# A change to a kernel

A Trainium2 kernel in raw Bass. Each change is traced through the code before it is run; then its result is given, and at the end why.

## The inputs

From the reference program:

~~~python
D_MODEL = 1024
BATCH = 1
SEQ = 256
DEPTH = 2
GRID_W = 64
CTX_LEN = 256
N_EVEN = (DEPTH + 1) // 2
N_ODD = DEPTH // 2
EPS = 1e-6
A_CH = D_MODEL // 2
CONV_K = 31
B_CH = D_MODEL // 2
B_HEADS = 8
B_HD = B_CH // B_HEADS
CHUNK = 128
IN_E = 2 * A_CH + 2 * B_CH
QK_NOPE = 128
QK_ROPE = 64
V_HD = 128
MLA_HEADS = D_MODEL // V_HD
Q_RANK = 384
KV_RANK = 256
IN_O = Q_RANK + KV_RANK + QK_ROPE
ROPE_AXIS = QK_ROPE // 2
ROPE_FREQS = ROPE_AXIS // 2
ROPE_BASE = 10000.0
Q_BLOCK = 128
ATTN_SCALE = (QK_NOPE + QK_ROPE) ** -0.5
D_FF = 2816
N_EXPERTS = 8
TOP_K = 2
D_EXPERT = 3584
DEPTH_2 = 1
HEAD_DIM = 64
ATTN_SCALE_2 = HEAD_DIM ** -0.5
SWA_HEADS = 8
SWA_KV_HEADS = 2
SWA_WINDOW = 128
SWA_Q = SWA_HEADS * HEAD_DIM
SWA_KV = SWA_KV_HEADS * HEAD_DIM
SSM_WIDTH = 512
SSM_GROUP = 16
SSM_GROUPS = SSM_WIDTH // SSM_GROUP
SSM_STATE = 64
DT_MIN = 0.001
DT_MAX = 0.1
MOBA_HEADS = 8
MOBA_KV_HEADS = 2
MOBA_BLOCK = 256
MOBA_TOPK = 3
MOBA_Q_CHUNK = 64
MOBA_Q = MOBA_HEADS * HEAD_DIM
def setup_inputs(seed=0):
    out = dict(first_inputs(seed))
    for name, value in second_inputs(seed + 1).items():
        if name != "x":
            out[name + "_2"] = value
    return out
def setup_inputs(seed=0):
    import zlib
    import numpy as np
    out = dict(_drawn_inputs(seed))
    spreads = {}
    factors = {'e_conv_b': 8.0,
     'e_ln_a_g': 7.093,
     'e_ln_a_b': 7.167,
     'e_ln_v_g': 8.0,
     'e_ln_v_b': 8.0,
     'e_b_s': 8.0,
     'o_g_q': 8.0,
     'o_g_kv': 8.0,
     'norm_mix_2': 5.911,
     'sinks_2': 77.425,
     'lam_re_2': 64.0,
     'lam_im_2': 37.52,
     'log_step_2': 39.384,
     'b_re_2': 52.28,
     'b_im_2': 53.024,
     'c_re_2': 52.872,
     'c_im_2': 51.68,
     'norm_ffn_2': 8.721,
     'norm_final_2': 22.541}
    for name, (base, spread) in spreads.items():
        noise = np.random.default_rng([zlib.crc32(name.encode()), seed]).standard_normal(out[name].shape)
        drawn = base * np.exp(spread * noise) if base else spread * noise
        out[name] = __import__('jax').numpy.asarray(drawn.astype(out[name].dtype))
    for name, factor in factors.items():
        out[name] = (out[name] * factor).astype(out[name].dtype)
    return out
~~~

## The kernel

This version passes the check below. Parts that the changes do not touch are left out, as marked.

~~~python
from contextlib import ExitStack
from dataclasses import dataclass
import numpy as np
import concourse.bass as bass
from concourse import mybir
F32 = mybir.dt.float32
F32R = mybir.dt.float32r
I32 = mybir.dt.int32
ALU = mybir.AluOpType
ACT = mybir.ActivationFunctionType
AX = mybir.AxisListType.X
P = 128
D = 1024
T = 256
KT = D // P
DEPTH = 2
# ... lines 17 to 24 left out
D_FF = 2816
FT = D_FF // P
N_EXPERTS = 8
# ... lines 28 to 30 left out
N_ITEMS = N_EXPERTS + SPARE
# ... lines 32 to 56 left out
HALVES, UP_HALVES = 42, 28
# ... lines 58 to 141 left out
def before(count, n=len(GROUPS)):
# ... lines 143 to 148 left out
LOOP_TURN = PLACES - TABLE_PLACES
LAST_USE = [max(range(p, STATIC_HALVES, PLACES)) for p in range(PLACES)]
LOOP_ORDER = sorted(range(TABLE_PLACES, PLACES), key=lambda p: LAST_USE[p])
LOOP_PLACES = [LOOP_ORDER[m % LOOP_TURN] for m in range(HALVES)]
# ... lines 153 to 198 left out
FFN_FIRST = 2
# ... lines 200 to 218 left out
PARAM_COLS, N_PARAM = columns([("c", 16), ("norm_g", 32), ("b_ada", 96), ("final_g", 8), ("norm_mix", 8),
# ... lines 220 to 222 left out
                               ("router", KT * N_EXPERTS)])
# ... lines 224 to 226 left out
(N_MIX0, N_FFN0, N_MIX1, N_KV, N_Q, N_MOE, N_MIX2, N_FFN2, N_END2) = range(9)
NORM_BANK = {N_FFN0: 0, N_END2: 0}
FOLDED = {N_FFN0: (4, 1), N_MIX1: (4, 2), N_MOE: (KT - 1, 3), N_MIX2: (KT, 4), N_FFN2: (KT - 1, 5)}
LN_A = "ln_a"
SPREAD = (N_MIX0, LN_A, N_FFN0, N_MIX1, N_END2)
BACK_AT = {LN_A: 2 * P}
def spread_width(n):
    return P if n == LN_A else NORMS[n][1] * T // 4
def spread_bank(n):
    return LNA_BANK if n == LN_A else NORM_BANK.get(n, 7)
def back_bank(n):
    return 0 if n == N_MIX0 else 4
def spread_row(n):
    return 0 if n == LN_A else n % 2
LOGIT_BANK, SUM_BANK, SHIFT_BANK, HTOK_BANK = 0, 2, 3, 4
def tiles_before(n):
    return sum(kt for kt, _, _ in NORMS[:n])
def by_set(n):
    return KT if n > N_MIX1 else 0
def h_before(n):
    return tiles_before(n) + by_set(n)
def scaled_before(n):
    return sum(kt for kt, _, mod in NORMS[:n] if mod) + by_set(n)
X_MIX0, X_FFN0, X_MIX1, X_MOE, X_MIX2, X_FFN2 = (KT * i for i in range(1, 7))
PROJ = ([(C2_A, "feat", 256, ("u", 0)), (C2_A, "feat", 384, ("u", 1)), (C2_A, "feat", 0, ("ka", 0)),
         (C2_B, "feat", 0, ("u", 2)), (C2_B, "feat", 128, ("u", 3)),
         (C2_B, "feat", 256, ("km", 0)), (C2_A, "tok", 128, ("va", 0)), (C2_B, "tok", 384, ("vm", 0))]
        + [(C2_QA + i // 2, "split", P * (i % 2), ("qa", i)) for i in range(4)]
        + [(C2_QM + i // 2, "split", P * (i % 2), ("qm", i)) for i in range(4)]
        + [(C2_GATE + i // 2, "split", 128 * (i % 2), ("gate", i)) for i in range(24)])
CHUNK_ITEMS = [[t for t, p in enumerate(PROJ) if p[0] == c] for c in range(C2_SWA)]
UNSCALED, SUM_AFTER = 5, 2
ROUNDS = 8
U_ITEM = {j: t for t, p in enumerate(PROJ) for j in range(4) if p[3] == ("u", j)}
def proj_bank(t):
    return (6, 0, 1, 2, 3, 7)[t] if t <= UNSCALED else 6 + t % 2
QA_ITEM = {j: t for t, p in enumerate(PROJ) for j in range(4) if p[3] == ("qa", j)}
def round_items(r):
    n = C2_QA + 2 * r
    return CHUNK_ITEMS[n] + CHUNK_ITEMS[n + 1] if r < ROUNDS else []
# ... lines 267 to 277 stand in the diff
def raw_landed(j):
    return 16 * sum(raw_parts(m) for m in range(j % 2, j + 1, 2))
def pre_part(s):
    j, c = divmod(s, 2)
    n = C2_SPLIT[2 * (j // 2)]
    return (n + c if n < C2_OUT else C2_OUT + 2 * c + (n - C2_OUT) // 2), j % 2
def build(nc, A, out):
    with ExitStack() as ctx:
        def sb(name, *shape, dt=F32):
            return ctx.enter_context(nc.sbuf_tensor(name, list(shape), dt))
        def sem(name):
            return ctx.enter_context(nc.semaphore(name))
        s_small_in = sem("small_in")
        s_x_mixer_in = sem("x_mixer_in")
        s_sums_ready = sem("sums_ready")
        s_roots_ready = sem("roots_ready")
        s_lo_ready = sem("lo_ready")
        s_w_in0 = sem("w_in0")
        s_w_in1 = sem("w_in1")
        s_w_in2 = sem("w_in2")
        s_ones_ready = sem("ones_ready")
        s_gate_u_in = sem("gate_u_in")
        s_val_in = sem("val_in")
        s_v_in = sem("v_in")
        s_silu_c = sem("silu_c")
        s_ada_used = sem("ada_used")
        s_ada_row = sem("ada_row")
        s_ada_cols = sem("ada_cols")
        s_mod_ready = sem("mod_ready")
        s_norm_sq = sem("norm_sq")
        s_norm_sum = sem("norm_sum")
        s_norm_std = sem("norm_std")
        s_folded = sem("folded")
        s_put_first = sem("put_first")
        s_norm_scaled = sem("norm_scaled")
        s_h_ready = sem("h_ready")
        s_x_updated = sem("x_updated")
        s_z_ready = sem("z_ready")
        s_tile_hi = sem("tile_hi")
# ... lines 317 to 346 left out
        s_stored1 = sem("stored1")
        s_raw_in0 = sem("raw_in0")
        s_raw_in1 = sem("raw_in1")
        s_pre_hi = sem("pre_hi")
# ... lines 351 to 447 left out
        stored = [s_stored0, s_stored1]
# ... lines 449 to 466 left out
        mod = sb("mod", P, DEPTH, 48, 2)
# ... lines 468 to 493 left out
        def pr(name):
            a, b = PARAM_COLS[name]
            return param[:, a:b]
# ... lines 497 to 506 left out
        with nc.sbuf_tensor("region", [P, REGION], F32) as region:
            pass
        region_r = sb("region_r", P, REGION, dt=F32R)
# ... lines 510 to 553 left out
        pre_hi = [reg_r(25088, 1024), reg_r(27136, 1024)]
# ... lines 555 to 587 left out
        shift_router = reg(28100, KT, N_EXPERTS)
# ... lines 589 to 679 left out
        def _(sp):
# ... lines 681 to 704 left out
                if n >= RING:
                    sp.wait_ge(s_ada_used, n - RING + 1)
                ada(n)
            for q in range(2):
                sp.wait_ge(s_ada_used, N_ADA - RING + q + 1)
                put_in(CH_OUT0 + q, slot(CH_OUT0 + q), cols(A["e_w_out"][0], 512 * q, 512))
            def up(n, c, w1, w3):
                put_in(n, slot(n)[:, :, 0:256], cols(w1, c, 256))
                put_in(n, slot(n)[:, :, 256:512], cols(w3, c, 256))
            def raw_load(j):
                n, half = C2_SPLIT[2 * (j // 2)], j % 2
                if j == 0:
                    sp.wait_ge(s_h_ready, h_before(N_FFN0) + KT)
                if j >= 2:
                    sp.wait_ge(s_pre_lo, 2 * (j - 2) + 2)
                to, done = pre_raw(j), raw_in[j % 2]
                if n < C2_SWA:
                    c = 0 if n == C2_QA else 1280 if n == C2_QM else 2048 + 256 * (n - C2_GATE)
                    sp.dma_start(to.rearrange("p (k n) -> p k n", k=4), cols(A["w_in_2"][0], c, 512, (512 * half, 512 * half + 512))
                                 ).then_inc(done, 16)
                    return
                if n >= C2_OUT:
                    at = 512 * ((n - C2_OUT) // 2) + 256 * half
                    sp.dma_start(to.rearrange("p (k n) -> p k n", k=2), cols(A["w_out_2"][0], 0, D, (at, at + 256))).then_inc(done, 16)
                    return
                w = A[{C2_SWA: "w_o_swa_2", C2_GLU: "w_glu_2", C2_MOBA: "w_o_moba_2", C2_SSM: "w_o_ssm_2"}[n]][0]
                if raw_parts(j) == 1:
                    sp.dma_start(to.rearrange("p (k n) -> p k n", k=2), cols(w, 0, D, (256 * half, 256 * half + 256))).then_inc(done, 16)
                    return
                for group in range(2):
                    rows = w[256 * group + 128 * half:256 * group + 128 * half + 128, :].rearrange("(k p) n -> p k n", p=HEAD)
                    sp.dma_start(to[HEAD * group:HEAD * group + HEAD, :].rearrange("p (k n) -> p k n", k=2), rows).then_inc(done, 16)
            def split_stores(s):
                n, i = pre_part(s)
                to = w_split[C2_SPLIT.index(n)]
                sp.wait_ge(s_pre_hi, s + 1)
                sp.dma_start(to[:, 1024 * i:1024 * i + 1024], pre_hi[s % 2].bitcast(F32)).then_inc(stored[s % 2], 16)
                sp.wait_ge(s_pre_lo, s + 1)
                sp.dma_start(to[:, HALF + 1024 * i:HALF + 1024 * i + 1024], pre_lo[s % 2].bitcast(F32)).then_inc(stored[s % 2], 16)
# ... lines 744 to 756 stand in the diff
                splits_before(used)
                sp.wait_ge(s_ffn_lo, used)
            for q in range(D_FF // 256):
                if q == 0:
                    sp.wait_ge(s_ada_used, N_ADA)
                elif q < RING:
                    sp.wait_ge(s_residual_ready, 4 * q)
                else:
                    ffn_wait(8 * (q - RING + 1))
                up(CH_UP + q, 256 * q, A["e_ffn_w1"][0], A["e_ffn_w3"][0])
            def down_split(q):
                return FU_UP + FU_DOWN * (q // 3) + min(8 * (q % 3 + 1), FT)
            for q in range(6):
                r0 = 1024 * (q % 3)
                r1 = min(r0 + 1024, D_FF)
                n = CH_DOWN + q
                if q < RING:
                    ffn_wait(8 * (D_FF // 256 - RING + q + 1))
                else:
                    ffn_wait(down_split(q - RING))
                put_in(n, slot(n, (r1 - r0) // P, 512), cols(A["e_ffn_w2"][0], 512 * (q // 3), 512, (r0, r1)))
            ffn_wait(down_split(3))
            put_in(CH_KV, slot(CH_KV, KT, 320), cols(A["o_w_in"][0], Q_RANK, KV_RANK + ROPE))
            ffn_wait(down_split(4))
# ... lines 781 to 792 stand in the diff
            put_in(CH_WO + 1, slot(CH_WO + 1), cols(A["o_w_o"][0], 512, 512))
            def half(e, m, p, count):
                if count is not None:
                    sp.wait_ge(s_half_used, count)
                if m < UP_HALVES:
                    block, mat, ks = up_half(m)
                    w = A["o_exp_w3" if mat else "o_exp_w1"][0, e]
                    if p == SPLIT_PLACE:
                        per = len(ks) // 2
                        for i in range(2):
                            sp.dma_start(half_piece(p, i).rearrange("p (k n) -> p k n", k=per),
                                         cols(w, UP_WIDE * block, 2 * sub_block(block), (P * ks[per * i], P * ks[per * i + per - 1] + P))
                                         ).then_inc(place_in[p], 16)
                        return
                    dst = half_place(p).rearrange("p (k n) -> p k n", k=len(ks))
                    src = cols(w, UP_WIDE * block, 2 * sub_block(block), (P * ks[0], P * ks[-1] + P))
                else:
                    at = 256 * (m - UP_HALVES)
                    rows = A["o_exp_w2"][0, e, at:at + 256, :]
                    if p == SPLIT_PLACE:
                        for i in range(2):
                            piece = (rows.rearrange("(p two) n -> p two n", two=2)[:, i, :] if block_of_tile(at // P) < UP_BLOCKS - 1
                                     else rows[P * i:P * i + P, :])
                            sp.dma_start(half_piece(p, i), piece).then_inc(place_in[p], 16)
                        return
                    if block_of_tile(at // P) < UP_BLOCKS - 1:
                        dst = half_place(p)
                        src = rows.rearrange("(p two) n -> p (two n)", two=2)
                    else:
                        dst = half_place(p).rearrange("p (k n) -> p k n", k=2)
                        src = cols(A["o_exp_w2"][0, e], 0, D, (at, at + 256))
                sp.dma_start(dst, src).then_inc(place_in[p], 16)
            first_free = {3: (s_qr_ready, 2), 5: (s_q_ready, MLA_HEADS // 2), 7: (s_wo_ready, 4), 9: (s_wo_ready, 8),
                          SPLIT_PLACE: (s_htok_t, 4)}
            for g, grp in enumerate(GROUPS):
                n0 = before(halves_of, g)
                if g == 1:
                    sp.wait_ge(s_items_ready, 2)
                ids = [0 if grp.first + j == 0 else
                       sp.value_load(item_list[0:1, grp.first + j:grp.first + j + 1], min_val=0, max_val=N_EXPERTS - 1)
# ... lines 833 to 837 left out
            def loop_item(e, i):
                for m in range(HALVES):
                    n = STATIC_HALVES + HALVES * i + m
                    if m >= LOOP_TURN:
                        used = n - LOOP_TURN + 1
                    elif i == 0:
                        used = LAST_USE[LOOP_PLACES[m]] + 1
                    else:
                        used = n - m - HALVES + max(m2 for m2 in range(HALVES) if LOOP_PLACES[m2] == LOOP_PLACES[m]) + 1
                    half(e, m, LOOP_PLACES[m], used)
            n_loop = sp.value_load(item_list[0:1, N_ITEMS:N_ITEMS + 1], min_val=1, max_val=1 + SPARE)
            for i in range(1 + SPARE):
                t = LAST.first + i
                if i == 0:
                    loop_item(sp.value_load(item_list[0:1, t:t + 1], min_val=0, max_val=N_EXPERTS - 1), i)
                    continue
                with sp.If(n_loop > i):
                    loop_item(sp.value_load(item_list[0:1, t:t + 1], min_val=0, max_val=N_EXPERTS - 1), i)
# ... lines 856 to 893 left out
        def _(pe):
# ... lines 895 to 940 left out
            def stay_busy(products, b):
                for _ in range(products):
                    pe.matmul(bank(b), ones[:, :], ident.unsqueeze(1).broadcast_to([P, 4, P]), start=True, stop=True)
# ... lines 944 to 1073 left out
            for c in range(FFN_FIRST):
                ffn_up(c, c)
            with pe.Fori(0, 3) as i:
                for q in range(3):
                    ffn_up(3 * i + FFN_FIRST + q, FFN_FIRST + q)
# ... lines 1079 to 1225 left out
            def token_logits(t, k):
                pe.wait_ge(s_h_ready, h_before(N_MOE) + k + 1)
                return pe.matmul(bank(LOGIT_BANK + t)[:, 0:N_EXPERTS], xg_moe[:, k, t * P:(t + 1) * P],
                                 pr("router").rearrange("p (k e) -> p k e", k=KT)[:, k, :], start=(k == 0), stop=(k == KT - 1))
# ... lines 1230 to 1237 left out
            group(bank(SHIFT_BANK)[:, 0:N_EXPERTS], [(ones[:, :], shift_router[:, k, :]) for k in range(KT)]).then_inc(s_logits_ready, 1)
# ... lines 1239 to 1626 left out
        def _(act):
# ... lines 1628 to 1649 left out
            def shift(n):
                kt, sets, _ = NORMS[n]
                layer, at = norm_place(n)
                for k in range(kt):
                    act.wait_ge(s_norm_scaled, scaled_before(n) + k + 1)
                    for s in range(sets):
                        a = act.activation(H[:, s, k, :], H[:, s, k, :], ACT.Identity, bias=mod[:, layer, at + k, s:s + 1])
# ... lines 1657 to 1664 left out
            act.activation(silu_c[:, :, 0:2], pr("c").rearrange("p (k s) -> p k s", k=KT), ACT.Silu).then_inc(s_silu_c, 1)
            act.activation(scr[:, 0, :], pr("log_step"), ACT.Exp).then_inc(s_ssm_theta, 1)
# ... lines 1667 to 1695 left out
            for k in range(KT):
                for v in range(2):
                    a = act.activation(H_hi[:, v, k, :], H[:, v, k, :], ACT.Identity, bias=mod[:, 0, k, v:v + 1],
# ... lines 1699 to 1741 left out
            for i in range(4):
                act.wait_ge(s_lna_scaled, i + 1)
                act.activation(conv_out[:, i, :], conv_out[:, i, :], ACT.Silu, bias=pr("ln_a_b")[:, i:i + 1],
                               scale=pr("ln_a_g")[:, i:i + 1])
# ... lines 1746 to 1754 left out
            def pre_split(s):
                n, i = pre_part(s)
                act.wait_ge(raw_in[s // 2 % 2], raw_landed(s // 2))
                if s >= 2:
                    act.wait_ge(stored[s % 2], 32 * (s // 2))
                for raw, hi in pre_views(pre_kind(n), s % 2, pre_raw(s // 2), pre_hi[s % 2]):
                    a = act.activation(hi, raw, ACT.Copy)
                a.then_inc(s_pre_hi, 1)
            def ffn_first():
                act.wait_ge(w_in[CH_UP % RING], landed(CH_UP))
                ffn_hi(0, 0, 0)
                ffn_hi(0, 0, 1)
            norm(N_FFN0, X, sq_ffn, updated(0), D, ffn_first)
            ffn_hi(0, 0, 2)
            ffn_hi(0, 0, 3)
            for k in range(KT):
                act.wait_ge(s_norm_scaled, scaled_before(N_FFN0) + k + 1)
                for s in range(2):
                    a = act.activation(f_hi[:, s, k, :], H[:, s, k, :], ACT.Identity, bias=mod[:, 0, 24 + k, s:s + 1])
                a.then_inc(s_tile_hi, 1)
            def ffn_silu(p, ps):
                act.wait_ge(s_ffn_used, pair_used(p))
                act.activation(ffn_s[:, ps % 3, :], bank(2 * (ps % 3)), ACT.Silu).then_inc(s_ffn_silu, 1)
            def ffn_up(c, cs):
                for u in range(0 if cs else 4, 8):
                    ffn_hi(c, cs, u)
                    if u % 4 == 1 and (u > 1 or cs > 0):
                        ffn_silu(2 * c + u // 4 - 1, 2 * cs + u // 4 - 1)
                    if 8 * c + u in PRE_AT:
                        pre_split(PRE_AT.index(8 * c + u))
            for c in range(D_FF // 256):
                act.wait_ge(w_in[(CH_UP + c) % RING], landed(CH_UP + c))
                ffn_up(c, c)
            for half in range(2):
                for k in range(FT):
                    u = FU_UP + FU_DOWN * half + k
                    n = CH_DOWN + 3 * half + k // 8
                    if k % 8 == 0:
                        act.wait_ge(w_in[n % RING], landed(n))
                    act.wait_ge(s_ffn_used, u + 1)
                    act.wait_ge(s_ffn_free, k + 1 + 3)
                    act.activation(g_hi[:, u % SPLIT, :], ffn_h[:, k, :], ACT.Copy)
                    act.activation(fw_hi[:, u % SPLIT, :], down_unit(half, k), ACT.Copy).then_inc(s_ffn_hi, 1)
                    if not half and k == 1:
                        ffn_silu(FT - 1, FT - 1)
                    if u in PRE_AT:
# ... lines 1801 to 1807 stand in the diff
                    act.wait_ge(s_norm_scaled, scaled_before(N_MIX1) + KT * s + k + 1)
                    act.activation(H[:, s, k, :], H[:, s, k, :], ACT.Identity, bias=mod[:, 1, k, s:s + 1]
                                   ).then_inc(s_h_ready, 1)
            def take_latent(dst, src, ready):
                act.wait_ge(s_lat_ready, ready)
                act.activation(dst, src, ACT.Copy).then_inc(s_lat_sb, 1)
            for i in range(2):
                take_latent(q_lat[:, 0, i, :], bank(3 + i)[:, 0:T], i + 1)
            act.wait_ge(w_in[CH_UKV % RING], landed(CH_UKV))
            for i in range(UKV_UNITS):
                k, half = divmod(i, 2)
                act.activation(ukv_hi[k][:, 1024 * half:1024 * half + 1024], ukv_part(i, ring), ACT.Copy).then_inc(s_weights_hi, 1)
            for i in range(2):
                take_latent(kv_lat[:, :, i, :], bank2(i), i + 3)
            norm(N_KV, kv_lat, sq, turned_over, KV_RANK, lambda: take_latent(q_lat[:, 0, 2, :], bank(5)[:, 0:T], 5))
            def split_latents():
                for k in range(2):
                    act.wait_ge(s_h_ready, h_before(N_KV) + k + 1)
                    act.activation(kv_hi[:, :, k, :], kv_lat[:, :, k, :], ACT.Copy).then_inc(s_values_hi, 1)
                take_latent(k_pe, bank2(2), 6)
            norm(N_Q, q_lat, sq, turned_over, Q_RANK, split_latents)
# ... lines 1829 to 1840 stand in the diff
                    if u >= 3:
                        act.wait_ge(s_pt_ready, u - 2)
                    act.activation(probs[:, u % 3, :], bank(S_BANKS[u % 4]), ACT.Exp, bias=neg_max[:, u % 4:u % 4 + 1],
                                   scale=MLA_SCALE, accum_out=row_sum[:, u % 4:u % 4 + 1]).then_inc(s_exp_ready, 1)
                if 2 <= u < UNITS + 2:
                    v = u - 2
                    act.wait_ge(s_pt_ready, v + 1)
                    if v >= 3:
                        act.wait_ge(s_pv_ready, v - 2)
                    act.activation(probsT[:, v % 3, :, :].rearrange("p i q -> p (i q)"), bank(3 + v % 2), ACT.Copy
                                   ).then_inc(s_pt_sb, 1)
                if u >= 3 and (u - 3) % 4 >= 2:
                    h, _ = mla_unit(u - 3)
                    act.wait_ge(s_pv_ready, u - 2)
                    act.activation(o_T[:, h, :], bank(5 + h % 2)[:, 0:T], ACT.Copy).then_inc(s_o_sb, 1)
            act.activation(warm[:, :], ones[:, 0:1], ACT.Sqrt)
            for k in range(KT):
                square(N_MOE, X, sq_moe, updated(X_FFN0), k)
                act.activation(xg_moe[:, k, :], X[:, 0, k, :], ACT.Identity, scale=gain[:, 3, k, 0:1]).then_inc(s_h_ready, 1)
            act.wait_ge(s_norm_sum, N_MOE + 1)
            act.activation(rtok, bank(SUM_BANK)[:, 0:2], ACT.Sqrt, bias=EPS, scale=1.0 / D).then_inc(s_norm_std, 1)
            act.wait_ge(s_norm_scaled, scaled_before(N_MOE) + 1)
            for i in range(4):
                act.wait_ge(s_htok_t, i + 1)
                act.activation(h_tok[:, i // 2, 512 * (i % 2):512 * (i % 2) + 512], bank(HTOK_BANK + i), ACT.Identity,
                               scale=rtok[:, i // 2:i // 2 + 1]).then_inc(s_htok_sb, 1)
            act.wait_ge(s_sums_ready, 3)
            act.activation(g2, gap, ACT.Exp).then_inc(s_gap_exp, 1)
            def tokens(g, grp):
                act.wait_ge(s_gather_ready, g + 1)
                cap, per = grp.cap(), grp.per_bank()
                for k in range(KT):
                    b, at = grp.gathered[k // per], cap * (k % per)
                    a = act.activation(x_full[:, k, 0:cap], psum[:, b, at:at + cap], ACT.Identity, bias=mod[:, 1, 24 + k, 0:1])
                    if k % 2:
                        a.then_inc(s_xg_ready, 1)
            def inner_turned(grp, block, p, ev):
                _, w, _, slot0 = grp.parts()[p]
                c, b = columns_of(block, w) // P, P // w
# ... lines 1880 to 1930 left out
            for i, k in enumerate(TAIL):
                act.wait_ge(s_x_updated, X_MIX1 + i + 1)
                act.activation(sq_both[:, k, 0:T], X[:, 0, k, :], ACT.Square)
                act.activation(sq_both[:, k, T:2 * T], X[:, 0, k, :], ACT.Square, scale=pr("final_g")[:, k:k + 1]).then_inc(s_norm_sq, 1)
# ... lines 1935 to 1947 left out
            def soft(a):
# ... lines 1949 to 1952 left out
                if a < 8:
                    x = act.activation(a_sink[:, a % 2, :], a_neg[:, a % 2, :], ACT.Exp, bias=pr("sinks")[:, head_of(a):head_of(a) + 1])
# ... lines 1955 to 2022 left out
            for k in range(KT):
                square(N_FFN2, X, sq2, updated(X_MOE), k)
                act.activation(n_hi[:, k, :], X[:, 0, k, :], ACT.Identity, scale=pr("norm_ffn")[:, k:k + 1]).then_inc(s_tile_hi, 1)
# ... lines 2026 to 2060 left out
        def _(dve):
# ... lines 2062 to 2104 left out
            def column(name):
                return lambda k, s: pr(name)[:, k:k + 1]
            def add_gated(dst_tile, ready, count, b, layer, at, sets):
                dve.wait_ge(ready, count)
                for s in range(sets):
                    x = X[:, s, dst_tile, :]
                    i = dve.scalar_tensor_tensor(x, bank2(b)[:, s, :], mod[:, layer, at + dst_tile, s:s + 1], x, ALU.mult, ALU.add)
                i.then_inc(s_x_updated, 1)
            def modulation(layer, first, last, gains, turned):
                dve.wait_ge(s_ada_cols, turned)
                b = pr("b_ada")[:, 48 * layer + first:48 * layer + last]
                at = 96 * layer
                dve.tensor_tensor(mod[:, layer, first:last, :],
                                  psum[:, 7, at + 2 * first:at + 2 * last].rearrange("p (v s) -> p v s", s=2),
                                  b.unsqueeze(2).broadcast_to([P, last - first, 2]), ALU.add).then_inc(s_mod_ready, 1)
                dve.drain()
                for w in gains:
                    i = 2 * layer + w
                    g = pr("norm_g")[:, 8 * i:8 * i + 8]
                    dve.scalar_tensor_tensor(gain[:, i, :, :], mod[:, layer, 24 * w + 8:24 * w + 16, :], 1.0,
                                             g.unsqueeze(2).broadcast_to([P, KT, 2]), ALU.add, ALU.mult)
# ... lines 2126 to 2133 left out
            lr, li = pr("lam_re"), pr("lam_im")
# ... lines 2135 to 2187 left out
            for k in range(KT):
                dve.wait_ge(s_tile_hi, k + 1)
                for v in range(2):
                    dve.tensor_scalar(H[:, v, k, :], H[:, v, k, :], gain[:, 0, k, v:v + 1], mod[:, 0, k, v:v + 1], ALU.mult, ALU.add)
# ... lines 2192 to 2194 left out
            taps = pr("conv_w").rearrange("p (i k) -> p i k", i=4)
            conv = [conv_out[:, i, :].rearrange("p (s t) -> p s t", s=2) for i in range(4)]
            def conv_tap(step):
                pair, k = divmod(step, CONV_K)
                for i in (2 * pair, 2 * pair + 1):
                    if k == 0:
                        x = dve.tensor_scalar(conv[i], apad[:, i, :, 0:T], taps[:, i, 0:1], pr("conv_b")[:, i:i + 1], ALU.mult, ALU.add)
# ... lines 2202 to 2233 left out
            dve.tensor_tensor(vln, vln, ln_v_g.unsqueeze(1).broadcast_to([P, 4, 512]), ALU.mult)
            dve.drain()
            dve.tensor_tensor(vln, vln, ln_v_b.unsqueeze(1).broadcast_to([P, 4, 512]), ALU.add).then_inc(s_v_ln, 4)
# ... lines 2237 to 2246 left out
            for j in range(4):
                dve.wait_ge(s_sgu_ready, j + 1)
                dve.tensor_tensor(sig[:, j, :].rearrange("p (n t) -> p n t", n=4), bank(j).rearrange("p (n t) -> p n t", n=4),
                                  b_s[:, j, :].unsqueeze(1).broadcast_to([P, 4, P]), ALU.add)
# ... lines 2251 to 2291 left out
            def pre_split(s):
                n, i = pre_part(s)
                dve.wait_ge(s_pre_hi, s + 1)
                his, los = (pre_views(pre_kind(n), s % 2, pre_raw(s // 2), v[s % 2]) for v in (pre_hi, pre_lo))
                for (raw, hi), (_, lo) in zip(his, los):
                    x = dve.tensor_tensor(lo, raw, hi.bitcast(F32), ALU.subtract)
                x.then_inc(s_pre_lo, 1)
            def ffn_tile_lo(k):
                dve.wait_ge(s_tile_hi, KT + k + 1)
                for s in range(2):
                    x = dve.scalar_tensor_tensor(f_lo[:, s, k, :], H[:, s, k, :], mod[:, 0, 24 + k, s:s + 1],
# ... lines 2303 to 2311 left out
            def ffn_up(c, cs):
                for u in range(0 if cs else 4, 8):
# ... lines 2314 to 2316 left out
                    if 8 * c + u in PRE_AT:
                        pre_split(PRE_AT.index(8 * c + u))
            for c in range(D_FF // 256):
                ffn_up(c, c)
            for half in range(2):
                for k in range(FT):
                    u = FU_UP + FU_DOWN * half + k
                    dve.wait_ge(s_ffn_hi, u + 1)
                    dve.tensor_tensor(g_lo[:, u % SPLIT, :], ffn_h[:, k, :], g_hi[:, u % SPLIT, :].bitcast(F32), ALU.subtract)
                    dve.tensor_tensor(fw_lo[:, u % SPLIT, :], down_unit(half, k), fw_hi[:, u % SPLIT, :].bitcast(F32),
                                      ALU.subtract).then_inc(s_ffn_lo, 1)
                    if not half and k == 1:
                        ffn_product(FT - 1, FT - 1)
                    if u in PRE_AT:
                        pre_split(PRE_AT.index(u))
                    if half and 5 <= k < 9:
                        add_gated(k - 5, s_ffn_used, half_used(0), k - 1, 0, 40, 2)
                    if half and 11 <= k < 14:
                        fold_squares(N_MIX1, sq_ffn, k - 10)
            for i in range(4, KT):
                add_gated(i, s_residual_ready, KT + i - 3, i - 4, 0, 40, 2)
            r = factor(N_MIX1)
            for s in range(2):
                for k in range(KT):
                    scaled(N_MIX1, H[:, s, k, :], X[:, s, k, :], gain[:, 2, k, s:s + 1], r[s]
                                             ).then_inc(s_norm_scaled, 1)
            for i in range(UKV_UNITS):
                dve.wait_ge(s_weights_hi, Z_GROUPS + i + 1)
                k, half = divmod(i, 2)
                dve.tensor_tensor(ukv_part(i, ring_r), ukv_part(i, ring), ukv_hi[k][:, 1024 * half:1024 * half + 1024].bitcast(F32),
                                  ALU.subtract).then_inc(s_weights_lo, 1)
            def latent_low(k):
                dve.wait_ge(s_values_hi, BO_TILES + k + 1)
                dve.tensor_tensor(kv_lo[:, :, k, :], kv_lat[:, :, k, :], kv_hi[:, :, k, :].bitcast(F32), ALU.subtract).then_inc(s_values_lo, 1)
            norm(N_KV, kv_lat, kv_lat, column("g_kv"), s_h_ready, latent_low)
            norm(N_Q, q_lat, q_lat, column("g_q"), s_h_ready)
            cos, sin = cn("cos"), cn("sin")
            dve.wait_ge(s_rot_ready, 1)
            dve.tensor_tensor(rot_t[:, 0, :], psum[:, 7, T:2 * T], sin, ALU.mult)
            dve.tensor_tensor(k_pe[:, 0, :], k_pe[:, 0, :], cos, ALU.mult)
            dve.drain()
            dve.tensor_tensor(k_pe[:, 0, :], k_pe[:, 0, :], rot_t[:, 0, :], ALU.add).then_inc(s_kpe_ready, 1)
            def take_values(i):
# ... lines 2360 to 2365 stand in the diff
                dve.tensor_tensor(rot_t[:, pair, :], bank2(7), sin.unsqueeze(1).broadcast_to([P, 2, T]), ALU.mult)
# ... lines 2367 to 2376 stand in the diff
                    dve.wait_ge(s_s_ready, u + 1)
                    dve.reduce_max(row_max[:, c], bank(S_BANKS[u % 4]), AX)
                    dve.drain()
                    dve.tensor_scalar(neg_max[:, c], row_max[:, c], -MLA_SCALE, None, ALU.mult).then_inc(s_m_ready, 1)
                if u:
                    v = u - 1
                    c = slice(v % 4, v % 4 + 1)
                    dve.wait_ge(s_exp_ready, v + 1)
# ... lines 2385 to 2390 stand in the diff
                    fold_squares(N_MOE, sq_moe, i)
            iota8 = cn("iota8").unsqueeze(1).broadcast_to([P, 2, 8])
            def wide(col):
                return col.unsqueeze(2).broadcast_to([P, 2, 8])
            def choose(values, top, chosen):
                dve.tensor_reduce(top, values, AX, ALU.max)
                dve.drain()
                dve.tensor_tensor(eq8, values, wide(top), ALU.is_equal)
                dve.drain()
                dve.scalar_tensor_tensor(eq8, eq8, -8.0, iota8, ALU.mult, ALU.add)
                dve.drain()
                dve.tensor_reduce(where1, eq8, AX, ALU.min)
                dve.drain()
                dve.tensor_tensor(chosen, iota_back.unsqueeze(1).broadcast_to([P, 2, 8]), wide(where1), ALU.is_equal)
                dve.drain()
            dve.wait_ge(s_logits_ready, 1)
            dve.tensor_copy(shift_logits, bank(SHIFT_BANK)[:, 0:N_EXPERTS])
            dve.wait_ge(s_norm_std, N_MOE + 1)
            dve.reciprocal(rtok, rtok).then_inc(s_norm_scaled, 1)
            dve.drain()
            dve.wait_ge(s_logits_ready, 2)
            for t in range(2):
                dve.scalar_tensor_tensor(logits[:, t, :], bank(LOGIT_BANK + t)[:, 0:N_EXPERTS], rtok[:, t:t + 1], shift_logits,
                                         ALU.mult, ALU.add)
            dve.drain()
            choose(logits, top1, first8)
            dve.scalar_tensor_tensor(work8, first8, -1e30, logits, ALU.mult, ALU.add)
            dve.drain()
            choose(work8, top2, second8)
            dve.tensor_tensor(mask8, first8, second8, ALU.add)
            dve.tensor_tensor(gap, top2, top1, ALU.subtract).then_inc(s_sums_ready, 1)
            dve.drain()
            dve.sem_inc(s_masks_ready, 1)
            dve.wait_ge(s_rank_ready, 1)
            dve.tensor_copy(rank8, bank(SUM_BANK)[:, 0:16].rearrange("p (t e) -> p t e", t=2))
            dve.tensor_copy(load8, bank(SUM_BANK)[:, 16:24])
            dve.drain()
            for t in range(2):
                x = dve.tensor_scalar(pick[:, t, 0:96], cn("iota")[:, 0:96], rank8[:, t, 0:1], mask8[:, t, 0:1], ALU.is_equal, ALU.mult)
# ... lines 2430 to 2443 left out
            def select_put(t, part, width, lowest, rank, gate):
                slots = put[:, t, part, :].rearrange("p (n s) -> p n s", s=width)
                return dve.tensor_scalar(slots, cn("iota")[:, lowest:lowest + width].unsqueeze(1).broadcast_to([P, P // width, width]),
# ... lines 2447 to 2482 left out
            dve.tensor_tensor(pairs8, key8.unsqueeze(1).broadcast_to([P, 8, 8]), key8.unsqueeze(2).broadcast_to([P, 8, 8]), ALU.is_gt)
# ... lines 2484 to 2486 left out
            dve.tensor_tensor(chosen13[:, 0:8, :], slot_place.unsqueeze(2).broadcast_to([P, 8, 8]),
                              place8.unsqueeze(1).broadcast_to([P, 8, 8]), ALU.is_equal)
# ... lines 2489 to 2504 left out
            dve.tensor_tensor(spare16, place16.unsqueeze(1).broadcast_to([P, SPARE, 16]),
                              iota8_row[:, 1:1 + SPARE].unsqueeze(2).broadcast_to([P, SPARE, 16]), ALU.is_equal)
            dve.drain()
            dve.tensor_tensor(spare16, spare16, more16.unsqueeze(1).broadcast_to([P, SPARE, 16]), ALU.mult)
            dve.drain()
            dve.tensor_tensor(chosen13[:, 8:N_ITEMS, :], spare16[:, :, 0:8], spare16[:, :, 8:16], ALU.add)
            by_slot(off5, spare16, off16.unsqueeze(1).broadcast_to([P, SPARE, 16]), spare16b)
            by_slot(ids_f[:, 0:N_ITEMS], chosen13, iota8_row.unsqueeze(1).broadcast_to([P, N_ITEMS, 8]), own13[:, 0:N_ITEMS, :])
# ... lines 2513 to 2516 left out
            for table, own in ((item_rank, rank8), (item_mask, mask8), (item_gate, gate8)):
                by_slot(table[:, :, 0:N_ITEMS], own.unsqueeze(2).broadcast_to([P, 2, N_ITEMS, 8]),
                        chosen13.unsqueeze(1).broadcast_to([P, 2, N_ITEMS, 8]), wide13)
                dve.memset(table[:, :, N_ITEMS], 0.0)
            dve.tensor_tensor(item_rank[:, :, N_EXPERTS:N_ITEMS], item_rank[:, :, N_EXPERTS:N_ITEMS],
                              off5.unsqueeze(1).broadcast_to([P, 2, SPARE]), ALU.subtract)
            dve.drain()
            dve.tensor_scalar(item_rank2, item_rank, float(P), None, ALU.subtract)
            dve.tensor_scalar(sink8, pr("sinks"), 1.0 / SCALE2, None, ALU.mult)
            dve.tensor_tensor(gain12[:, :], pr("final_g"), pr("norm_mix"), ALU.mult)
# ... lines 2527 to 2534 left out
            def add_expert(i, y):
                x = X[:, 0, i, :]
                return dve.scalar_tensor_tensor(x, y, mod[:, 1, 40 + i, 0:1], x, ALU.mult, ALU.add)
# ... lines 2538 to 2599 left out
            for k in range(KT):
                dve.scalar_tensor_tensor(X[:, 0, k, :], X[:, 0, k, :], pr("final_g")[:, k:k + 1], r1, ALU.mult, ALU.mult)
            for j in range(4):
                x = dve.tensor_scalar(diag_d[:, j, :], ident, pr("d_skip")[:, j:j + 1], None, ALU.mult)
# ... lines 2604 to 2610 left out
            def turns(tab, r, chunks):
                t = tab[:, 2 * r:2 * r + 2, :]
                return t.unsqueeze(2).broadcast_to([P, 2, 2, SSM_L]) if chunks else t
# ... lines 2614 to 2630 left out
            def state_scan(r, c):
                at = slice(c * SSM_L, (c + 1) * SSM_L)
                tiles = [(2 * r + i) % 4 for i in range(2)]
                for i in range(2):
                    decay = mag[:, 2 * r + i:2 * r + i + 1].broadcast_to([P, SSM_L])
# ... lines 2636 to 2741 left out
            def ff_tile_lo(k):
                dve.wait_ge(s_tile_hi, 3 * KT + k + 1)
                dve.scalar_tensor_tensor(n_lo[:, k, :], X[:, 0, k, :], pr("norm_ffn")[:, k:k + 1], n_hi[:, k, :].bitcast(F32),
# ... lines 2745 to 2793 left out
        def _(pool):
# ... lines 2795 to 2801 left out
            while n < SSM_L:
                pool.drain()
                ar, ai = rot_re[:, :, 0:n], rot_im[:, :, 0:n]
                br, bi = (t[:, :, n - 1:n].broadcast_to([P, SSM_TILES, n]) for t in (rot_re, rot_im))
# ... lines 2806 to 2825 left out
            fr, fi = (f.unsqueeze(2).broadcast_to([P, SSM_TILES, 16]) for f in (f_re, f_im))
# ... lines 2827 to 2846 left out
            r2 = rstd[:, N_FFN2 % 2, 0:T].unsqueeze(1).broadcast_to([P, 2, T])
# ... lines 2848 to 2855 left out
def constants():
# ... lines 2857 to 2863 left out
    put("iota", np.broadcast_to(np.arange(P, dtype=f), (P, P)))
    put("iota8", np.broadcast_to(np.arange(8, dtype=f), (P, 8)))
# ... lines 2866 to 2881 left out
def pack(v):
# ... lines 2883 to 2891 left out
    cols = {"c": c, "norm_g": tiles(v["norm_g"]), "b_ada": tiles(v["b_ada"]), "final_g": tiles(v["final_g"]),
# ... lines 2893 to 2896 left out
            "sinks": np.broadcast_to(np.asarray(v["sinks_2"])[0], (P, 8)),
            "router": np.asarray(v["o_router"])[0].reshape(KT, P, N_EXPERTS).transpose(1, 0, 2).reshape(P, -1)}
# ... lines 2899 to 2901 left out
    ln = [np.broadcast_to(np.asarray(v[n])[0], (P, 512)) for n in ("e_ln_v_g", "e_ln_v_b")]
# ... lines 2903 to 2924 left out
~~~

## The check

Each version is built for the chip and then run in the instruction-level simulator with its race detector on. The run must end, and the outputs must be finite and agree with the reference within bounds. A version can fail by a data race, a semaphore race, a deadlock, NaN or inf, wrong values, a read of memory that it has not written, or a refusal by the build. The simulator fills memory that was never written with NaN and refuses most reads of bytes that still belong to an earlier tile.

## Change 1, to the kernel above

~~~diff
--- before.py
+++ after.py
@@ -267,11 +267,11 @@
 def head_of(a):
     return 8 * (a // 8) + (a % 8) // 2 + 4 * (a % 2)
 PRE_PARTS = 2 * len(C2_SPLIT)
-PRE_FIRST, PRE_UNITS = (1, 3, 5, 7), ((2, 4, 5, 7), (2, 4, 7), (2, 4, 7))
-PRE_DOWN = ((0, 2, 4, 6, 8, 10, 12, 14, 16, 18, 20), (0, 2, 3, 4, 9, 11, 13, 15, 16, 17))
-PRE_AT = ([6, 7] + [8 + u for u in PRE_FIRST] + [8 * c + u for c in range(FFN_FIRST, D_FF // 256) for u in PRE_UNITS[(c - FFN_FIRST) % 3]]
+PRE_EARLY = 48
+PRE_UNITS = ((2, 4, 7), (2, 4, 5, 7), (2, 4, 7))
+PRE_DOWN = ((1, 4, 7, 10, 13, 16, 19), (1, 4, 7, 9, 11, 14, 17))
+PRE_AT = ([7] + [8 + u for u in PRE_UNITS[0]] + [8 * c + u for c in range(FFN_FIRST, D_FF // 256) for u in PRE_UNITS[(c - FFN_FIRST) % 3]]
           + [FU_UP + FU_DOWN * half + k for half in range(2) for k in PRE_DOWN[half]])
-PRE_AT = PRE_AT[:PRE_PARTS]
 def raw_parts(j):
     n = C2_SPLIT[2 * (j // 2)]
     return 2 if n in (C2_SWA, C2_MOBA) else 1
@@ -744,13 +744,13 @@
             split_done = 0
             def splits_before(used):
                 nonlocal split_done
-                while split_done < PRE_PARTS and PRE_AT[split_done] < used:
+                while split_done < PRE_EARLY and PRE_AT[split_done] < used:
                     s = split_done
                     if s == 0:
                         raw_load(0)
                         raw_load(1)
                     split_stores(s)
-                    if s % 2 and (s + 1) // 2 + 1 < PRE_PARTS // 2:
+                    if s % 2 and (s + 1) // 2 + 1 < PRE_EARLY // 2:
                         raw_load((s + 1) // 2 + 1)
                     split_done += 1
             def ffn_wait(used):
@@ -781,12 +781,17 @@
             put_in(CH_Q, slot(CH_Q, KT, Q_RANK), cols(A["o_w_in"][0], 0, Q_RANK))
             ffn_wait(down_split(5))
             put_in(CH_UKV, slot(CH_UKV, 2, 2048), cols(A["o_w_ukv"][0], 0, 2048))
-            assert split_done == PRE_PARTS
-            for i in range(2):
-                sp.wait_ge(stored[i], 16 * PRE_PARTS)
+            assert split_done == PRE_EARLY
             sp.wait_ge(s_lat_ready, 6)
             for q in range(2):
                 put_in(CH_UQ + q, slot(CH_UQ + q, 3, 768), cols(A["o_w_uq"][0], 768 * q, 768))
+                raw_load(PRE_EARLY // 2 + q)
+            for s in range(PRE_EARLY, PRE_PARTS):
+                split_stores(s)
+                if s % 2 and s < PRE_PARTS - 4:
+                    raw_load((s + 1) // 2 + 1)
+            for i in range(2):
+                sp.wait_ge(stored[i], 16 * PRE_PARTS)
             sp.wait_ge(s_v_ready, 8)
             put_in(CH_WO, slot(CH_WO), cols(A["o_w_o"][0], 0, 512))
             sp.wait_ge(s_q_ready, 2)
@@ -1801,7 +1806,7 @@
                         pre_split(PRE_AT.index(u))
                     if half and 7 <= k < 11:
                         square(N_MIX1, X, sq_ffn, updated(X_MIX0), k - 7)
-            act.wait_ge(stored[1], 16 * PRE_PARTS)
+            act.wait_ge(stored[1], 16 * PRE_EARLY)
             norm(N_MIX1, X, sq_ffn, updated(X_MIX0), D, first=4)
             for s in range(2):
                 for k in range(KT):
@@ -1829,12 +1834,17 @@
             for h in range(MLA_HEADS):
                 act.wait_ge(s_kn_ready, h + 1)
                 act.activation(k_n[:, h, :, :], bank2(h % 4), ACT.Copy).then_inc(s_kn_sb, 1)
+                if h in (2, 6):
+                    pre_split(PRE_EARLY + h // 4)
             for j in range(MLA_HEADS // 2):
                 act.wait_ge(s_q_ready, j + 1)
                 b = 2 * (j % 2)
                 for half in range(2):
                     act.activation(q_n[:, 2 * j + half, :], bank(b + half)[:, 0:T], ACT.Copy)
                 act.activation(q_r[:, j, :], bank(b)[:, T:2 * T], ACT.Copy).then_inc(s_q_sb, 1)
+                pre_split(PRE_EARLY + 2 + j)
+            for s in range(PRE_PARTS - 2, PRE_PARTS):
+                pre_split(s)
             for u in range(UNITS + 3):
                 if u < UNITS:
                     act.wait_ge(s_m_ready, u + 1)
@@ -2360,6 +2370,8 @@
                 dve.wait_ge(s_v_ready, i + 1)
                 dve.tensor_copy(v_tok[:, i // 2, 512 * (i % 2):512 * (i % 2) + 512], bank(4 + i % 3)).then_inc(s_v_sb, 1)
             dve.tensor_scalar(iota_back, cn("iota8"), 8.0, None, ALU.subtract)
+            for s in range(PRE_EARLY, PRE_EARLY + 4):
+                pre_split(s)
             for i in range(2):
                 dve.wait_ge(s_rot_ready, i + 2)
                 pair = slice(2 * i, 2 * i + 2)
@@ -2367,10 +2379,14 @@
                 dve.tensor_tensor(q_r[:, pair, :], q_r[:, pair, :], cos.unsqueeze(1).broadcast_to([P, 2, T]), ALU.mult)
                 dve.drain()
                 dve.tensor_tensor(q_r[:, pair, :], q_r[:, pair, :], rot_t[:, pair, :], ALU.add).then_inc(s_qr_ready, 1)
+                if i == 0:
+                    pre_split(PRE_EARLY + 4)
                 for v in range(2) if i == 0 else range(2, 8):
                     take_values(v)
-            dve.tensor_tensor(shift_router, pr("router").rearrange("p (k e) -> p k e", k=KT),
-                              mod[:, 1, 24:32, 0:1].broadcast_to([P, KT, N_EXPERTS]), ALU.mult)
+                    if v == 4:
+                        pre_split(PRE_EARLY + 5)
+            for s in range(PRE_PARTS - 2, PRE_PARTS):
+                pre_split(s)
             for u in range(UNITS + 1):
                 if u < UNITS:
                     c = slice(u % 4, u % 4 + 1)
@@ -2385,6 +2401,9 @@
                     dve.reciprocal(row_sum[:, c], row_sum[:, c])
                     dve.drain()
                     dve.tensor_scalar(probs[:, v % 3, :], probs[:, v % 3, :], row_sum[:, c], None, ALU.mult).then_inc(s_p_ready, 1)
+            dve.wait_ge(stored[1], 16 * PRE_PARTS)
+            dve.tensor_tensor(shift_router, pr("router").rearrange("p (k e) -> p k e", k=KT),
+                              mod[:, 1, 24:32, 0:1].broadcast_to([P, KT, N_EXPERTS]), ALU.mult)
             for i in range(KT):
                 add_gated(i, s_wo_ready, i + 1, i, 1, 16, 1)
                 if 0 < i < KT - 1:
~~~

### Trace

1. The diff, hunk by hunk.
   - Constants: `PRE_EARLY = 48`, new `PRE_UNITS`, `PRE_DOWN` and `PRE_AT`, and no truncation to `PRE_PARTS`.
   - SP `splits_before`: stops at `PRE_EARLY`, raw loads included.
   - SP after the `CH_UKV` put: raw loads and stores of parts 48 and up are added between the `CH_UQ` and `CH_WO` puts. The `stored` waits move behind them.
   - ACT: the `stored[1]` wait before `norm(N_MIX1...)` drops to `16 * PRE_EARLY`.
   - ACT: `pre_split` is added in the k_n loop, in the q loop and after it.
   - DVE: `pre_split` is added before the rotations, between them, in the value copies and after them.
   - DVE: `shift_router` moves behind the attention units, after a wait on `stored[1]`.

2. Counts. The split set holds 16 QA/QM/gate chunks, two each for SWA, GLU, MOBA and SSM by `n + c`, and four OUT chunks by `C2_OUT + 2 * c + ...`. That is 28, so PRE_PARTS = 56, consistent with the old list: 2 + 4 + 30 + 21 = 57, cut to 56. The new list is 1 + 3 + nine chunks at 4+3+3, 3+... Chunks 2..10 are three periods of 3+4+3 = 10, giving 30. The total is 34 + 7 + 7 = 48 = PRE_EARLY.

3. Are all 48 handled by `assert split_done == PRE_EARLY`? The last entry is second-half k = 17, and `down_split(5)` ends at k = 22 of that half. The entries rise: 7, 10, 12, 15, 18, and so on. The assertion holds.

4. Early handshake, first trips. Part 0 is at unit 7. The SP wait for used = 8 issues raw 0 and 1, then store 0. ACT part 2 at unit 12 needs `stored[0] >= 32`, which is store 0. Part 3 at unit 15 needs `stored[1] >= 32`, which is store 1 in the window to 16. Part 4 at unit 18 needs raw 2, issued after store 1, whose wait is pre_lo 2. No cycle appears. In the down phase, k = 1, 4, 7 fall in the first window and behave alike. ACT's `u in range(4, 8)` for c = 0 contains 7, so part 0 is executed by both ACT and DVE.

5. Raw loads. Early stores issue raw up to 23, since s = 45 gives 24, which fails `< 24` only after s = 43 gave 23. Late code issues 24 and 25. Then s = 49 gives 26, s = 51 gives 27, and s = 53 fails `s < 52`. Raws 0..27 are each loaded once. `raw_load(24)` waits for pre_lo 46 and `raw_load(25)` for 48, both reached early. Raw 26 waits for 50 and raw 27 for 52.

6. Which parts run late? ACT runs 48 at h = 2, 49 at h = 6, 50..53 for j = 0..3, then 54 and 55. DVE runs 48..51, 52 after the first rotation, 53 at v = 4, then 54 and 55. Both run ascending and complete, so `s_pre_hi` and `s_pre_lo` reach 56.

7. Can ACT and DVE block each other? ACT part 48 needs raw 24, which SP issues after lat_ready 6, already signalled by PE for the `k_pe` copy before. It also needs `stored[0] >= 768`, which is 24 stores of 32. ACT part 50 needs `stored[0] >= 800`, that is DVE's part 48, run with no intervening wait. ACT part 51 follows `s_q_sb` 2, and DVE waits for it ahead of rot_ready 2. The rotation of pair 0 reads q_r 0 and 1, so it already needed that ACT point.

8. DVE part 52 stands before `take_values(0)` and waits for ACT j = 2, thus q_ready 3. Could PE need values 0 or 1 taken before producing q 2? Values use banks 4 + i % 3, so values 0, 1, 2 fit in 4, 5, 6 without a copy. Value 3 is the first to reuse bank 4. PE's ordering of value 3 against q 2 is in left-out lines, so a cycle is possible only if value 3 precedes q 2. The printed DVE order takes just two values before the second rotation and shows no such cycle.

9. DVE part 53 waits for ACT j = 3, which rot_ready 3 already implies up to `s_q_sb` 4. ACT part 53 needs `stored[1] >= 832`, which is store 51, and raw 26. ACT part 54 needs raw 27, issued after store 51, and `stored[0] >= 864`, store 52. Part 55 needs store 53, hence DVE at v = 4. ACT's units need DVE's `s_m_ready`, produced after all values anyway, so holding ACT there adds no cycle.

10. SP: stores 48..55 now precede the `CH_WO` put. That weight is used after attention, and none of the splits depends on it. The two waits for 896 are 28 stores of 32 each, an exact total. Completion increments are full 16s, and both semaphores are read only where every earlier store of that parity is demanded. Two stores of one part share a semaphore, but each wait is for the whole 32, so partial fills cannot satisfy it.

11. Memory. `pre_hi[1]` is region 27136..28160, and `shift_router` is 28100..28164, so they overlap. The old place of the write would now race with stores of odd parts. The new `stored[1] >= 896` demands every odd hi and lo store before the write. Even-part buffers at 25088 lie elsewhere, and the later `CH_WO` put, which `s_wo_ready` needs, waits on both semaphores. Overlaps of the pre buffers with the MLA buffers lie in left-out lines. ACT's weakened wait of 768 covers all odd early stores.

12. `shift_router` reader. PE's shift group reads it. DVE writes it before `add_gated(..., 1, 16, 1)` increments `s_x_updated`. ACT's `xg_moe` copies wait for those updates before `s_h_ready`, and `token_logits` waits on `s_h_ready`. If at least one such wait precedes the shift group, the write is ordered. Lines 1230 to 1237 between the definition and the group are left out. The group follows the token helper in program text, which fits that order without proving it. Bank 3 and its reader are unchanged.

13. Operands. ACT and DVE late splits use the same SBUF views as early ones. OUT parts have raw count 1, and `raw_landed` sums the same way. Nothing new touches PSUM.

14. Weighing. No printed line gives a failure. The riskiest new access is the moved `shift_router` write against the odd stores and the PE read. The first is closed by `dve.wait_ge(stored[1], 16 * PRE_PARTS)`, and the second by the `s_x_updated` to `s_h_ready` chain if the unseen lines place it first. Residual risk is an unseen overlap in the region or the PE order of step 8. The forecast is a pass.

Verdict before the run: it passes the check (chance of passing: 70 in 100).

### Result

The version passed the check.

## Why change 1 passed

A near version failed with a data race:

~~~text
RaceCondition: Single-core race (core 0)
WRITE(region) without proper synchronization with prior op READ(region_r) that updates stored1 to 880, but this WRITE only waited on stored1 >= 864. The prior op is SDMA packets on HWDGE queue of SP (qSPDynamicHW) engines 0,1,2,3,4,5,6,7,8,9,10,11,12,13,14,15 (#212 on engine 0).
Prior Instruction I-449 :  SP DMACopy wait:S[pre_hi]>=56 out=[dt.float32@w_split_set+14156800:[[4096, 128], [1, 1024]]] in=[dt.float32@region_r_set+27136:[[28288, 128], [1, 1024]]] queue=qSPDynamicHW mode=Copy oob_is_err=True cce_op=AluOpType.bypass single_packet=False ant_dge_precooked=True  update:S[stored1]+=16
[cut]
~~~

From that version to this one:

~~~diff
--- before.py
+++ after.py
@@ -2388,6 +2388,4 @@
             for s in range(PRE_PARTS - 2, PRE_PARTS):
                 pre_split(s)
-            dve.tensor_tensor(shift_router, pr("router").rearrange("p (k e) -> p k e", k=KT),
-                              mod[:, 1, 24:32, 0:1].broadcast_to([P, KT, N_EXPERTS]), ALU.mult)
             for u in range(UNITS + 1):
                 if u < UNITS:
@@ -2404,4 +2402,7 @@
                     dve.drain()
                     dve.tensor_scalar(probs[:, v % 3, :], probs[:, v % 3, :], row_sum[:, c], None, ALU.mult).then_inc(s_p_ready, 1)
+            dve.wait_ge(stored[1], 16 * PRE_PARTS)
+            dve.tensor_tensor(shift_router, pr("router").rearrange("p (k e) -> p k e", k=KT),
+                              mod[:, 1, 24:32, 0:1].broadcast_to([P, KT, N_EXPERTS]), ALU.mult)
             for i in range(KT):
                 add_gated(i, s_wo_ready, i + 1, i, 1, 16, 1)
~~~

The likeliest break is `shift_router = reg(28100, KT, N_EXPERTS)`: 64 columns, 28100 to 28164, of which 60 lie inside the odd split buffer `reg_r(27136, 1024)`, which ends at 28160. In the kernel before the change ACT waited `act.wait_ge(stored[1], 16 * PRE_PARTS)` before N_MIX1's shifts, so all odd stores were complete well before DVE wrote it. The change weakens that wait to 16 × 48 = 768 and sends eight parts later.

The near version kept the write straight after the last `pre_split`. Its strongest protection was ACT's wait for part 55, 32 × 27 = 864, inherited through `s_pre_hi`. The message names exactly that: I-449, waiting `S[pre_hi]>=56`, reads `region_r` at 27136 and raises stored1 to 880, while the WRITE had waited only for 864. That store of part 55's high half could still be reading.

This version places `dve.wait_ge(stored[1], 16 * PRE_PARTS)` directly before the write. Its 896 equals 28 odd parts × 2 stores × 16, so both stores of part 55 are complete. The deciding rule, that DVE may overwrite the source of an SP store only after a wait that shows that store complete, comes from the message; the DMA page of the Trainium skill agrees that only the full increment shows completion.

The trace in hindsight. The forecast was right, and step 11 decided it: it found the overlap, said the old place "would now race with stores of odd parts", and closed it with the 896 wait. The near version's message confirms that.



Step 2's make-up of the 28 split chunks rests on the left-out `C2_SPLIT`. Step 8's order of value 3 against q 2, step 11's overlaps with other buffers, and step 12's place of the shift group all rest on left-out lines. The pass settles these for the simulator: no cycle, no race and right values were found. It settles nothing about the chip.

To carry over. To carry over: when DMA stores are moved later and a wait on them is weakened, list every buffer that overlaps their source and check that each later compute writer is behind a wait for the full count including the last store before it, its own wait or one inherited through another engine, not just the count that the last producer needed.
